# A change to a kernel

A Trainium2 kernel in Tile. Each change is traced through the code before it is run; then its result is given, and at the end why.

## The inputs

From the reference program:

~~~python
D_MODEL = 1024
BATCH = 1
SEQ = 512
DEPTH = 1
MIX_WIDTH = D_MODEL // 2
N_BRANCH = 4
EPS = 1e-6
RWKV_HEAD_DIM = 64
RWKV_HEADS = MIX_WIDTH // RWKV_HEAD_DIM
RWKV_DECAY_LORA = 64
RWKV_A_LORA = 64
RWKV_G_LORA = 128
RWKV_DECAY_SCALE = 0.6065306597
RWKV_GN_EPS = 64e-5
GLA_HEADS = 4
GLA_DK = MIX_WIDTH // 2
GLA_DV = MIX_WIDTH
GLA_GATE_LORA = 16
GLA_TAU = 16.0
GLA_CHUNK = 16
MLSTM_HEADS = 4
MLSTM_DQK = MIX_WIDTH // 2
MLSTM_DV = MIX_WIDTH
MLSTM_CONV = 4
MLSTM_CHUNK = 64
SSD_HEADS = 8
SSD_HEAD_DIM = MIX_WIDTH // SSD_HEADS
SSD_GROUPS = 2
SSD_HPG = SSD_HEADS // SSD_GROUPS
SSD_STATE = 128
SSD_CONV = 4
SSD_CHUNK = 128
SSD_CONV_DIM = MIX_WIDTH + 2 * SSD_GROUPS * SSD_STATE
D_FF = 2816
FFN_CONV = 3
RWKV_IN = 3 * MIX_WIDTH + RWKV_DECAY_LORA + RWKV_A_LORA + RWKV_G_LORA
GLA_IN = 2 * GLA_DK + 2 * GLA_DV + GLA_GATE_LORA
MLSTM_IN = 2 * MLSTM_DQK + 2 * MLSTM_DV + 2 * MLSTM_HEADS
SSD_IN = MIX_WIDTH + SSD_CONV_DIM + SSD_HEADS
GATE_IN = N_BRANCH * D_MODEL
~~~

The reference program's inputs, by name, type and shape:

~~~text
x: float32 [1, 512, 1024]
mix_norm_g: float32 [1, 1024]
w_in: float32 [1, 1024, 10528]
rwkv_mu: float32 [1, 1792]
rwkv_w0: float32 [1, 512]
rwkv_w_up: float32 [1, 64, 512]
rwkv_a0: float32 [1, 512]
rwkv_a_up: float32 [1, 64, 512]
rwkv_g_up: float32 [1, 128, 512]
rwkv_k_k: float32 [1, 512]
rwkv_k_a: float32 [1, 512]
rwkv_r_k: float32 [1, 8, 64]
rwkv_gn_g: float32 [1, 512]
rwkv_gn_b: float32 [1, 512]
gla_f_up: float32 [1, 16, 256]
gla_f_bias: float32 [1, 256]
gla_norm_g: float32 [1, 128]
mlstm_conv_w: float32 [1, 4, 512]
mlstm_conv_b: float32 [1, 512]
mlstm_i_bias: float32 [1, 4]
mlstm_f_bias: float32 [1, 4]
mlstm_norm_g: float32 [1, 512]
ssd_conv_w: float32 [1, 4, 1024]
ssd_conv_b: float32 [1, 1024]
ssd_dt_bias: float32 [1, 8]
ssd_a_log: float32 [1, 8]
ssd_d: float32 [1, 8]
ssd_norm_g: float32 [1, 512]
branch_proj: float32 [1, 4, 512, 1024]
w_out: float32 [1, 1024, 1024]
ffn_norm_g: float32 [1, 1024]
ffn_up: float32 [1, 1024, 5632]
ffn_conv_w: float32 [1, 3, 5632]
ffn_conv_b: float32 [1, 5632]
ffn_down: float32 [1, 2816, 1024]
final_norm_g: float32 [1024]
~~~

## The kernel

This version passes the check below. Parts that the changes do not touch are left out, as marked.

~~~python
from contextlib import ExitStack
import numpy as np
import concourse.bass as bass
import concourse.tile as tile
from concourse import mybir
from concourse._compat import with_exitstack
F32 = mybir.dt.float32
F32R = mybir.dt.float32r
AF = mybir.ActivationFunctionType
ALU = mybir.AluOpType
PSUM = bass.MemoryType.PSUM
DRAM = bass.MemoryType.DRAM
P = 128
T = 512
D = 1024
KD = D // P
MIX = 512
D_FF = 2816
NF = D_FF // P
EPS = 1e-6
GN_EPS = 64e-5
DECAY = 0.6065306597
FA, FB, FC, FD, FG = 0, 1792, 3344, 4888, 6432
HD = 64
C = 64
NCH = T // C
NB = T // P
TAPS = {}
PARTS = None
NW, NWG, NWR = 15, 24, 10
def _head_cols(base, hf, j):
    heads = (4 * hf + j, 4 * hf + 2 + j)
    return np.concatenate([base + h * HD + np.arange(HD) for h in heads])
def _perm():
    return np.concatenate([_head_cols(0, hf, j) for hf in range(2) for j in range(2)])
# ... lines 36 to 39 left out
    for hf in range(2):
# ... lines 41 to 60 left out
FM = _fm_order()
FM_NAMES = list(FM)
FM_AT = {n: i for i, n in enumerate(FM_NAMES)}
TM_COLS = {"gv": FB + 512, "sz": FD, "mv": FC + 512}
TM_AT = {n: 4 * i for i, n in enumerate(TM_COLS)}
_PF = [("mu", 14), ("w0", 4), ("a0", 4), ("kk", 4), ("ka", 4), ("rk", 4), ("gng", 4), ("gnb", 4),
       ("glb", 2), ("glg", 1), ("mcw", 16), ("mcb", 4), ("mng", 4), ("scw", 32), ("scb", 8), ("sng", 4),
       ("fcw", 132), ("fcb", 44), ("smb", 1), ("sma", 1)]
PF_AT, _n = {}, 0
for _name, _k in _PF:
    PF_AT[_name] = _n
    _n += _k
NPF = _n
def _consts():
    s = np.arange(P)[:, None]
    t = np.arange(P)[None, :]
    ident = (s == t).astype(np.float32)
    causal = (s <= t).astype(np.float32)
    bd32 = causal * (s // 32 == t // 32)
    s6, t6 = np.arange(P)[:, None] % 64, np.arange(64)[None, :]
    inc, st = (s6 <= t6).astype(np.float32), (s6 < t6).astype(np.float32)
    maskz = np.concatenate([inc, st, st, inc], axis=1)
    i2 = (s6 == t6).astype(np.float32)
    ob = np.stack([(np.arange(P) < 64), (np.arange(P) >= 64)], axis=1).astype(np.float32)
    return np.ascontiguousarray(np.concatenate([ident, causal, bd32, maskz, i2, ob], axis=1, dtype=np.float32))
_CW = [("ident", 128), ("causal", 128), ("bd32", 128), ("maskz", 256), ("i2", 64), ("ob", 2)]
# ... lines 87 to 90 left out
NC_ = _n
# ... lines 92 to 96 left out
    small = np.zeros((D, P), np.float32)
# ... lines 98 to 103 left out
    wo = f["w_out"][0].reshape(4, 2, P, 2, 512).transpose(3, 0, 2, 1, 4).reshape(8, P, D)
    up = f["ffn_up"][0].reshape(KD, P, 2, NF, P).transpose(3, 2, 1, 0, 4).reshape(2 * NF, P, D)
    dn = f["ffn_down"][0].reshape(NF // 2, 2, P, 2, 512).transpose(3, 0, 2, 1, 4).reshape(NF, P, D)
    pm = _perm()
# ... lines 108 to 116 left out
    rk = f["rwkv_r_k"][0].reshape(-1)
    pf = np.concatenate([
        np.stack(mus, 1), cols(f["rwkv_w0"][0][pm]), cols(f["rwkv_a0"][0][pm]), cols(f["rwkv_k_k"][0][pm]),
        cols(f["rwkv_k_a"][0][pm]), cols(rk[pm]), cols(f["rwkv_gn_g"][0]), cols(f["rwkv_gn_b"][0]),
        cols(f["gla_f_bias"][0]), cols(f["gla_norm_g"][0]),
        np.concatenate([cols(f["mlstm_conv_w"][0][k]) for k in range(4)], 1), cols(f["mlstm_conv_b"][0]), cols(f["mlstm_norm_g"][0]),
        np.concatenate([cols(f["ssd_conv_w"][0][k]) for k in range(4)], 1), cols(f["ssd_conv_b"][0]), cols(f["ssd_norm_g"][0]),
        np.concatenate([cols(f["ffn_conv_w"][0][k]) for k in range(3)], 1), cols(f["ffn_conv_b"][0]), smb, sma], axis=1)
    wau = np.concatenate([f["rwkv_w_up"][0][:, pm], f["rwkv_a_up"][0][:, pm]], axis=0)
    gup = f["rwkv_g_up"][0]
    fup = f["gla_f_up"][0]
# ... lines 128 to 132 left out
def kernel_body(ctx: ExitStack, tc: tile.TileContext, A, out):
    nc = tc.nc
    V, S, G, PE = nc.vector, nc.scalar, nc.gpsimd, nc.tensor
    def on(p):
        return PARTS is None or p in PARTS
    def tap(name, ap):
        if name in TAPS:
            nc.sync.dma_start(TAPS[name], ap)
    cp = ctx.enter_context(tc.tile_pool(name="cp", bufs=1))
    wp = ctx.enter_context(tc.tile_pool(name="wp", bufs=1))
    psd = ctx.enter_context(tc.tile_pool(name="psd", bufs=4, space=PSUM))
    psm = ctx.enter_context(tc.tile_pool(name="psm", bufs=4, space=PSUM))
    dr = ctx.enter_context(tc.tile_pool(name="dr", bufs=1, space=DRAM))
    def pd():
        return psd.tile([P, T], F32, tag="d", name="psd")
    def pm():
        return psm.tile([P, T], F32, tag="m", name="psm")
    cst = cp.tile([P, NC_], F32, name="cst")
    pf = cp.tile([P, NPF], F32, name="pf")
    K = {n: cst[:, a:b] for n, (a, b) in C_AT.items()}
    ident = K["ident"]
    def col(name, i=0, lo=0, hi=P):
        return pf[lo:hi, PF_AT[name] + i:PF_AT[name] + i + 1]
    def split_w(src):
        raw = wp.tile([P, D], F32, tag="raw", name="raw", bufs=2)
        nc.sync.dma_start(raw, src)
        parts = []
        for h in range(2):
            hi = wp.tile([P, 512], F32R, tag="hi", name="hi", bufs=3)
            lo = wp.tile([P, 512], F32R, tag="lo", name="lo", bufs=3)
            hs = slice(512 * h, 512 * h + 512)
            with tc.high_priority(400):
                S.copy(hi, raw[:, hs])
                V.tensor_tensor(lo, raw[:, hs], hi.bitcast(F32), op=ALU.subtract)
            parts.append((hi, lo))
        return parts
    def mm3(ps, lh, ll, rh, rl, first, last):
        PE.matmul(ps, lh, rh, start=first, stop=False)
        PE.matmul(ps, lh, rl, start=False, stop=False)
        PE.matmul(ps, ll, rh, start=False, stop=last)
    x_v = A["x"].rearrange("(b p) d -> p b d", p=P)
    mhalf = cp.tile([P, 32], F32, name="mhalf")
    V.memset(mhalf, -0.5)
    one = cp.tile([P, 1], F32, name="one")
    V.memset(one, 1.0)
    def rpow(dst, src, scale, eps):
        w = src.shape[-1]
        V.tensor_scalar(dst, src, scalar1=scale, scalar2=eps, op0=ALU.mult, op1=ALU.add)
        G.tensor_tensor(dst, dst, mhalf[0:dst.shape[0], 0:w], op=ALU.pow)
    def split_fm(hi, lo, ps):
        S.copy(hi, ps)
        V.tensor_tensor(lo, ps, hi.bitcast(F32), op=ALU.subtract)
    uh = cp.tile([P, KD, T], F32R, name="uh")
    ul = cp.tile([P, KD, T], F32R, name="ul")
    def norm_T(xt, gb, b, pool, dh, dl):
        sq = pool.tile([P, D], F32, tag="sq", name="sq", bufs=1)
        ss = pool.tile([P, 1], F32, tag="ss", name="ss", bufs=2)
        S.activation(sq, xt, AF.Square, accum_out=ss)
        rpow(ss, ss, 1.0 / D, EPS)
        un = pool.tile([P, D], F32, tag="un", name="un", bufs=2)
        V.scalar_tensor_tensor(un, xt, ss, gb, op0=ALU.mult, op1=ALU.mult)
        for q in range(2):
            ps = pm()
# ... lines 196 to 200 left out
    np_ = p0.enter_context(tc.tile_pool(name="np", bufs=1))
    xt = np_.tile([P, NB, D], F32, name="xt")
    nc.sync.dma_start(xt[:, 0], x_v[:, 0])
    g1 = np_.tile([P, D], F32, name="g1")
# ... lines 205 to 214 left out
    mx = ExitStack()
    mp = mx.enter_context(tc.tile_pool(name="mp", bufs=1))
    def fm(name):
        w = split_w(A["wfm"][FM_AT[name]])
        ps = pd()
        for k in range(KD):
            hi, lo = w[k // 4]
            ks = slice((k % 4) * P, (k % 4 + 1) * P)
            mm3(ps, hi[:, ks], lo[:, ks], uh[:, k], ul[:, k], k == 0, k == KD - 1)
        return ps
    def tm(name):
        pss = [pd() for _ in range(NB)]
        for q in range(4):
            w = split_w(A["wtm"][TM_AT[name] + q])
            for kk in range(2):
                hi, lo = w[kk]
                k = 2 * q + kk
                first, last = k == 0, k == KD - 1
                for b in range(NB):
                    bs = slice(b * P, (b + 1) * P)
                    PE.matmul(pss[b], uh[:, k, bs], hi, start=first, stop=False)
                    PE.matmul(pss[b], uh[:, k, bs], lo, start=False, stop=False)
                    PE.matmul(pss[b], ul[:, k, bs], hi, start=False, stop=last)
        return pss
    wpool = [mp, NW]
    def t2(pool=None):
        pl, n = pool or wpool
        return pl.tile([P, T], F32, tag="w", name="w", bufs=n)
    def resets(n):
        m = t2()
        G.memset(m, 1.0)
        G.memset(m[:, 0:T:n], 0.0)
        return m
    wau = mp.tile([P, 512], F32, name="wau")
    nc.scalar.dma_start(wau, A["wau"])
    gup = mp.tile([P, 512], F32, name="gup")
    nc.scalar.dma_start(gup, A["gup"])
    fup = mp.tile([16, 256], F32, name="fup")
    nc.scalar.dma_start(fup, A["fup"])
    dskip = mp.tile([P, 8], F32, name="dskip")
    nc.scalar.dma_start(dskip, A["gvec"][3 * D:3 * D + 8].partition_broadcast(P))
    V.tensor_scalar(dskip, dskip, scalar1=0.5, scalar2=None, op0=ALU.mult)
    omu = mp.tile([P, 14], F32, name="omu")
    V.tensor_scalar(omu, pf[:, PF_AT["mu"]:PF_AT["mu"] + 14], scalar1=-1.0, scalar2=1.0, op0=ALU.mult, op1=ALU.add)
    hwa = mp.tile([P, 8], F32, name="hwa")
    V.tensor_scalar(hwa, pf[:, PF_AT["w0"]:PF_AT["w0"] + 8], scalar1=0.5, scalar2=None, op0=ALU.mult)
    oka = mp.tile([P, 4], F32, name="oka")
    V.tensor_scalar(oka, pf[:, PF_AT["ka"]:PF_AT["ka"] + 4], scalar1=-1.0, scalar2=1.0, op0=ALU.mult, op1=ALU.add)
    hng = mp.tile([P, 5], F32, name="hng")
    V.tensor_scalar(hng[:, 0:1], col("glg"), scalar1=0.5, scalar2=None, op0=ALU.mult)
    V.tensor_scalar(hng[:, 1:5], pf[:, PF_AT["mng"]:PF_AT["mng"] + 4], scalar1=0.5, scalar2=None, op0=ALU.mult)
    rkb = mp.tile([P, 4, HD], F32, name="rkb")
    V.tensor_copy(rkb, pf[:, PF_AT["rk"]:PF_AT["rk"] + 4].unsqueeze(2).to_broadcast([P, 4, HD]))
    merged = [None] * KD
    def out_tiles(i):
        oh = mp.tile([P, 4, T], F32R, tag="oh", name=f"oh{i}", bufs=1)
        ol = mp.tile([P, 4, T], F32R, tag="ol", name=f"ol{i}", bufs=1)
        return oh, ol
    def emit_out(name, os_):
        oh, ol = out_tiles(name)
        for j in range(4):
            S.copy(oh[:, j], os_[j])
            G.tensor_tensor(ol[:, j], os_[j], oh[:, j].bitcast(F32), op=ALU.subtract)
        tap(name + "oh", oh.bitcast(F32))
        tap(name + "ol", ol.bitcast(F32))
        return oh, ol
    def branch(i, oh, ol, kind, mh=None, ml=None):
        w = None
        for j in range(KD):
            if j % 2 == 0:
                w = split_w(A["bp"][i * 4 + j // 2])
            pg = fm(f"gt{i * 8 + j}")
            th = t2()
            S.activation(th, pg, AF.Tanh, scale=0.5)
            ps = pd()
            bh, bl = w[j % 2]
            for k in range(4):
                cs = slice(k * P, (k + 1) * P)
                mm3(ps, bh[:, cs], bl[:, cs], oh[:, k], ol[:, k], k == 0, k == 3)
            if kind == "first":
                merged[j] = mp.tile([P, T], F32, tag="mg", name=f"mg{j}", bufs=KD)
                V.scalar_tensor_tensor(merged[j], th, 1.0, ps, op0=ALU.add, op1=ALU.mult)
            else:
                V.scalar_tensor_tensor(th, th, 1.0, ps, op0=ALU.add, op1=ALU.mult)
                if kind == "mid":
                    G.tensor_tensor(merged[j], merged[j], th, op=ALU.add)
                else:
                    G.tensor_tensor(th, merged[j], th, op=ALU.add)
                    S.copy(mh[:, j], th)
                    G.tensor_tensor(ml[:, j], th, mh[:, j].bitcast(F32), op=ALU.subtract)
    def shift(ps, mi):
        y = t2()
        S.activation(y, ps, AF.Identity, scale=omu[:, mi:mi + 1])
        V.scalar_tensor_tensor(y[:, 1:T], ps[:, 0:T - 1], col("mu", mi), y[:, 1:T], op0=ALU.mult, op1=ALU.add)
        return y
    def rwkv_lo():
        wa = mp.tile([P, T], F32, name="wa")
        ps = fm("wa")
        S.activation(wa, ps, AF.Identity, scale=omu[:, 0:1])
        V.scalar_tensor_tensor(wa[:, 1:T], ps[:, 0:T - 1], col("mu", 0), wa[:, 1:T], op0=ALU.mult, op1=ALU.add)
        S.activation(wa[0:64], wa[0:64], AF.Tanh)
        sg = mp.tile([P, T], F32, name="sg")
        ps = fm("gl")
        S.activation(sg, ps, AF.Identity, scale=omu[:, 1:2])
        V.scalar_tensor_tensor(sg[:, 1:T], ps[:, 0:T - 1], col("mu", 1), sg[:, 1:T], op0=ALU.mult, op1=ALU.add)
        S.activation(sg, sg, AF.Tanh, scale=0.5)
        V.tensor_scalar(sg, sg, scalar1=0.5, scalar2=0.5, op0=ALU.mult, op1=ALU.add)
        return wa, sg
    def rwkv_proj(hf):
        m0 = 2 + 6 * hf
        jt = lambda j: 2 * hf + j
        ks = [shift(fm(f"k{hf}{j}"), m0 + j) for j in range(2)]
        psn = pm()
        for j in range(2):
            sq = t2()
            S.activation(sq, ks[j], AF.Square, scale=col("kk", jt(j)))
            for b in range(NB):
                PE.matmul(psn[:, j * 8 + b:j * 8 + b + 5:4], sq[:, b * P:(b + 1) * P], K["ob"], start=True, stop=True)
        nn = mp.tile([P, 16], F32, tag="nn", name="nn", bufs=1)
        V.tensor_scalar(nn, psn[:, 0:16], scalar1=1e-24, scalar2=None, op0=ALU.max)
        G.tensor_tensor(nn, nn, mhalf[:, 0:16], op=ALU.pow)
        pst = pm()
        PE.transpose(pst[0:16, 0:P], nn, ident)
        nt = mp.tile([16, P], F32, tag="nt", name="nt", bufs=2)
        V.tensor_copy(nt, pst[0:16, 0:P])
        nd = dr.tile([2, 2, T], F32, name=f"nd{hf}")
        nc.sync.dma_start(nd.rearrange("j h (b t) -> (j h b) t", b=NB), nt)
        nb = [t2(), t2()]
        for j in range(2):
            for h2 in range(2):
                nc.sync.dma_start(nb[j][64 * h2:64 * h2 + 64], nd[j, h2, :].partition_broadcast(64))
        rs = [shift(fm(f"r{hf}{j}"), m0 + 2 + j) for j in range(2)]
        vs = []
        for j in range(2):
            ps = fm(f"v{hf}{j}")
            y = t2()
            S.activation(y, ps, AF.Identity, scale=omu[:, m0 + 4 + j:m0 + 5 + j])
            V.scalar_tensor_tensor(y[:, 1:T], ps[:, 0:T - 1], col("mu", m0 + 4 + j), y[:, 1:T], op0=ALU.mult, op1=ALU.add)
            vs.append(y)
        return ks, rs, vs, nb
    def rwkv_half(hf, wa, sg, os_, ks, rs, vs, nb):
        m0 = 2 + 6 * hf
        jt = lambda j: 2 * hf + j
        UV = [None] * NCH
        for pr in range(NCH // 2):
# ... lines 360 to 362 left out
            for par in range(2):
                c = 2 * pr + par
                UV[c] = rp.tile([P, 4, HD], F32, tag="uv", name=f"uv{hf}{c}", bufs=8)
                rr = slice(64 * par, 64 * par + 64)
                S.copy(UV[c][rr].rearrange("p a b -> p (a b)"), psv[rr, 0:256])
        bks, krs, rks = [], [], []
        Dk = rp.tile([P, 2, NCH], F32, tag="Dk", name="Dk", bufs=2)
        rs64 = resets(C)
        for j in range(2):
            jj = jt(j)
            js = slice(jj * P, (jj + 1) * P)
            psw = pm()
            PE.matmul(psw, wau[0:64, js], wa[0:64, :], start=True, stop=True)
            lw = t2()
            S.activation(lw, psw, AF.Tanh, scale=0.5, bias=hwa[:, jj:jj + 1])
            V.tensor_scalar(lw, lw, scalar1=-0.5 * DECAY, scalar2=-0.5 * DECAY, op0=ALU.mult, op1=ALU.add)
            cc = lw
            V.tensor_tensor_scan(cc, data0=rs64, data1=lw, initial=0.0, op0=ALU.mult, op1=ALU.add)
            E3 = t2()
# ... lines 382 to 384 left out
            S.activation(E2, cc, AF.Exp, scale=-1.0)
            psa = pm()
            PE.matmul(psa, wau[64:128, js], wa[64:128, :], start=True, stop=True)
            at = t2()
# ... lines 389 to 396 left out
            bk = rp.tile([P, NCH, P], F32, tag="b4", name="bk", bufs=3)
# ... lines 398 to 401 left out
            kr = rp.tile([P, NCH, 3, C], F32, tag="kr", name="kr", bufs=2)
# ... lines 403 to 415 left out
        for h2 in range(2):
            psb = pm()
            for j in range(2):
                PE.matmul(psb[64 * j:64 * j + 64, :], rkb[64 * h2:64 * h2 + 64, jt(j), :], rks[j][64 * h2:64 * h2 + 64, :], start=True, stop=True)
# ... lines 420 to 422 left out
        lr = dr.tile([64, 32, 64], F32, name=f"lr{hf}")
        zms, GA = [], [None] * NCH
        for pr in range(NCH // 2):
            zm = rp.tile([P, 2, 2, 384], F32, tag="zm", name=f"zm{hf}{pr}", bufs=4)
# ... lines 427 to 444 left out
            for par in range(2):
                c = 2 * pr + par
                a = 64 if par == 0 else 0
                cs = 4 * (par * 4 + pr)
                nc.sync.dma_start(lr[:, cs:cs + 4, :].rearrange("s (j x) t -> s j (x t)", j=2), zm[a:a + 64, par, :, 128:256])
                vr = slice(64 - a, 128 - a)
                psa = pm()
                GA[c] = rp.tile([P, 2, 2, HD], F32, tag="ga", name=f"ga{hf}{c}", bufs=8)
                for h2 in range(2):
                    orow = slice(64 - 64 * h2, 128 - 64 * h2)
                    for j in range(2):
                        o = 128 + 64 * h2
                        PE.matmul(psa[orow, j * HD:(j + 1) * HD], zm[vr, par, j, o:o + 64], UV[c][vr, 2 * h2 + j], start=True, stop=True)
                    S.copy(GA[c][orow, h2].rearrange("p a b -> p (a b)"), psa[orow, 0:128])
                    if c == 0:
                        G.memset(GA[c][64 * h2:64 * h2 + 64, h2], 0.0)
            zms.append(zm)
        Ls = rp.tile([P, 32, 32], F32, tag="b4", name="Ls", bufs=3)
        for i in range(2):
            nc.sync.dma_start(Ls[32 * i:32 * i + 32], lr[32 * i:32 * i + 32, :, 32 * i:32 * i + 32].rearrange("s u t -> u s t"))
        M = rp.tile([P, 32, 32], F32, tag="b4", name="Mi", bufs=3)
        Ls, M = Ls[0:64], M[0:64]
        Mf = M.rearrange("p a b -> p (a b)")
        tmpf = rp.tile([64, 256], F32, tag="Mt", name="Mt", bufs=1)
# ... lines 469 to 477 left out
        mnd = dr.tile([64, 32, 32], F32, name=f"mnd{hf}")
        mtd = dr.tile([64, 32, 32], F32, name=f"mtd{hf}")
        nc.sync.dma_start(mnd, M)
        nc.sync.dma_start(mtd, Ls)
        MT = rp.tile([P, 16, 64], F32, tag="MT", name="MT", bufs=1)
        MN = t2().rearrange("p (u t) -> p u t", u=16)
        G.memset(MT, 0.0)
        for par in range(2):
# ... lines 486 to 495 left out
        for par in range(2):
# ... lines 497 to 507 left out
        Yt = rp.tile([P, NCH, 2, HD], F32, tag="b4", name="Yt", bufs=3)
        for c in range(NCH):
            pr, par = c // 2, c % 2
            a = 64 if par == 0 else 0
            ur = slice(a, a + 64)
            zm, uv, ga = zms[pr], UV[c], GA[c]
            psx = pm()
            x4 = psx.rearrange("p (u t) -> p u t", t=HD)
            for h2 in range(2):
                for j in range(2):
                    PE.matmul(x4[ur, 2 * h2 + j], krs[j][:, c, 2 - 2 * h2], ga[:, h2, j], start=True, stop=True)
            xs = rp.tile([P, 256], F32, tag="xs", name="xs", bufs=2)
            V.tensor_scalar(xs[ur], psx[ur, 0:256], scalar1=-1.0, scalar2=None, op0=ALU.mult)
            for h2 in range(2):
                for j in range(2):
                    PE.matmul(x4[ur, 4 + 2 * h2 + j], MT[ur, pr * 4 + j * 2 + h2, :], xs[ur, (2 * h2 + j) * HD:(2 * h2 + j + 1) * HD], start=True, stop=True)
            V.tensor_copy(uv[ur].rearrange("p a b -> p (a b)"), psx[ur, 256:512])
            for h2 in range(2):
# ... lines 526 to 528 left out
                for j in range(2):
                    js = slice(j * HD, (j + 1) * HD)
                    lz = zm[:, par, j, 0:128] if h2 == 0 else zm[:, par, j, 256:384]
                    if c:
                        ri = krs[j][rr, c, 0:2] if h2 == 0 else krs[j][rr, c, 1:3]
                        PE.matmul(psy[:, js], ri.rearrange("p a b -> p (a b)"), ga[rr, h2, j], start=True, stop=False)
                    PE.matmul(psy[:, js], lz, uv[:, 2 * h2 + j], start=(c == 0), stop=True)
                if c < NCH - 1:
                    V.tensor_tensor(GA[c + 1][rr, h2], psy[rr, 0:128].rearrange("p (j v) -> p j v", j=2),
                                    Dk[rr, :, c:c + 1].to_broadcast([64, 2, HD]), op=ALU.mult)
                S.copy(Yt[yr, c].rearrange("p a b -> p (a b)"), psy[yr, 0:128])
        tap(f"Yt{hf}", Yt)
        m1 = rp.tile([P, 16], F32, tag="gm", name="gm", bufs=1)
        Yv = Yt.rearrange("p c j v -> p (c j) v")
        V.tensor_reduce(m1, Yv, axis=mybir.AxisListType.X, op=ALU.add)
        V.tensor_scalar(m1, m1, scalar1=1.0 / HD, scalar2=None, op0=ALU.mult)
        V.tensor_tensor(Yv, Yv, m1.unsqueeze(2).to_broadcast([P, 16, HD]), op=ALU.subtract)
        sq = rp.tile([P, 16, HD], F32, tag="b4", name="gsq", bufs=3)
        S.activation(sq, Yv, AF.Square)
        v1 = rp.tile([P, 16], F32, tag="gv", name="gv", bufs=1)
        V.tensor_reduce(v1, sq, axis=mybir.AxisListType.X, op=ALU.add)
        rpow(v1, v1, 1.0 / HD, GN_EPS)
        V.tensor_tensor(Yv, Yv, v1.unsqueeze(2).to_broadcast([P, 16, HD]), op=ALU.mult)
        o2 = [t2(), t2()]
        for q in range(2):
# ... lines 554 to 560 left out
        for h2 in range(2):
            jn = 2 * hf + h2
            psg = pm()
            PE.matmul(psg, gup[:, jn * P:(jn + 1) * P], sg, start=True, stop=True)
            G.tensor_tensor(o2[h2], o2[h2], bvs[h2], op=ALU.add)
            V.tensor_tensor(o2[h2], o2[h2], psg, op=ALU.mult)
            os_[jn] = o2[h2]
    smt = mp.tile([P, T], F32, name="smt")
    lsg = mp.tile([P, T], F32, name="lsg")
    def small():
        w = split_w(A["wsm"][0])
        ps = pd()
        for k in range(KD):
            hi, lo = w[k // 4]
            ks = slice((k % 4) * P, (k % 4 + 1) * P)
            mm3(ps, hi[:, ks], lo[:, ks], uh[:, k], ul[:, k], k == 0, k == KD - 1)
        S.activation(smt, ps, AF.Identity, bias=col("smb"))
        ab = t2()
        S.activation(ab, ps, AF.Abs, bias=col("smb"))
        S.activation(ab, ab, AF.Exp, scale=-1.0)
        S.activation(lsg, ab, AF.Ln, bias=one)
    def gla():
        qs, ks, E = [], [], []
        for p in range(2):
            ps = pm()
            PE.matmul(ps, fup[:, p * P:(p + 1) * P], smt[0:16, :], start=True, stop=True)
# ... lines 587 to 600 left out
        for p in range(2):
# ... lines 602 to 614 left out
            dk = mp.tile([P, 16], F32, tag="gdk", name="gdk", bufs=2)
# ... lines 616 to 628 left out
            U = [t2() for _ in range(4)]
# ... lines 630 to 642 left out
            for h2 in range(2):
# ... lines 644 to 662 left out
                o = t2()
# ... lines 664 to 671 left out
        rn = mp.tile([P, 16], F32, tag="grn", name="grn", bufs=1)
# ... lines 673 to 682 left out
    def row_bcast(rn, n, name):
        pst = pm()
        PE.transpose(pst[0:4 * n, 0:P], rn, ident)
        nt = mp.tile([4 * n, P], F32, tag="nt", name="nt", bufs=2)
        V.tensor_copy(nt, pst[0:4 * n, 0:P])
        nd = dr.tile([n, T], F32, name=name)
# ... lines 689 to 695 left out
    def conv4(ps, w, b, n, i):
        y = t2()
        S.activation(y, ps, AF.Identity, scale=col(w, 3 * n + i), bias=col(b, i))
        for k in range(3):
            d = 3 - k
            V.scalar_tensor_tensor(y[:, d:T], ps[:, 0:T - d], col(w, k * n + i), y[:, d:T], op0=ALU.mult, op1=ALU.add)
        th = t2()
        S.activation(th, y, AF.Tanh, scale=0.5)
        V.scalar_tensor_tensor(y, th, 1.0, y, op0=ALU.add, op1=ALU.mult)
        return y
    def mlstm():
        q = [conv4(fm(f"mq{i}"), "mcw", "mcb", 4, i) for i in range(4)]
        fr = slice(64, 68)
        lf, B, g, M = t2(), t2(), t2(), t2()
        V.scalar_tensor_tensor(lf[fr], smt[fr], 0.0, lsg[fr], op0=ALU.min, op1=ALU.subtract)
        ones = t2()
        G.memset(ones, 1.0)
        V.tensor_tensor_scan(B[fr], data0=ones[fr], data1=lf[fr], initial=0.0, op0=ALU.mult, op1=ALU.add)
        S.copy(g[fr], smt[32:36])
        V.tensor_tensor(g[fr], g[fr], B[fr], op=ALU.subtract)
        V.tensor_tensor_scan(M[fr], data0=g[fr], data1=g[fr], initial=0.0, op0=ALU.max, op1=ALU.max)
        V.tensor_tensor(lf[fr], B[fr], M[fr], op=ALU.add)
        V.tensor_scalar(lf[fr], lf[fr], scalar1=-80.0, scalar2=None, op0=ALU.max)
        S.activation(lf[fr], lf[fr], AF.Exp, scale=-1.0)
        md = dr.tile([4, T], F32, name="md")
        nc.sync.dma_start(md, M[fr])
        Mb = []
        for h in range(4):
            mb = t2((ro, NWR))
# ... lines 725 to 730 left out
        gt = mp.tile([P, NB, 8], F32, tag="mgt", name="mgt", bufs=1)
# ... lines 732 to 734 left out
        for b in range(NB):
            v = mp.tile([P, 4, P + 1], F32, tag="w", name="mv", bufs=NW)
# ... lines 737 to 740 left out
        for h in range(4):
# ... lines 742 to 754 left out
            st = mp.tile([P, NB, 2], F32, tag="mst", name="mst", bufs=2)
# ... lines 756 to 778 left out
    def ssd(sp):
        sr = slice(96, 104)
        X = [conv4(fm(f"sx{i}"), "scw", "scb", 8, i) for i in range(8)]
        Bs, Cs = X[4:6], X[6:8]
        dt, ah = t2(), t2()
        V.scalar_tensor_tensor(dt[sr], smt[sr], 0.0, lsg[sr], op0=ALU.max, op1=ALU.add)
        ea = mp.tile([P, 1], F32, name="ea")
        S.activation(ea, col("sma"), AF.Exp)
        V.tensor_scalar(ah[sr], dt[sr], scalar1=ea[sr], scalar2=-1.0, op0=ALU.mult, op1=ALU.mult)
        rs = resets(P)
        V.tensor_tensor_scan(rs[sr], data0=rs[sr], data1=ah[sr], initial=0.0, op0=ALU.mult, op1=ALU.add)
        ah = rs
        ad = dr.tile([8, T], F32, name="ad")
# ... lines 792 to 797 left out
        tk = mp.tile([P, NB, 2, 8], F32, tag="stk", name="stk", bufs=1)
# ... lines 799 to 808 left out
        for b in range(NB):
            bs = slice(b * P, (b + 1) * P)
            ahb = sp.tile([P, 8, P], F32, tag="sab", name="sab", bufs=2)
            nc.sync.dma_start(ahb, ad[:, bs].partition_broadcast(P))
            dtk, atk = tk[:, b, 0], tk[:, b, 1]
            f = mp.tile([P, 5, 8], F32, tag="sf", name="sf", bufs=2)
# ... lines 815 to 838 left out
            Bt = sp.tile([P, 2, P], F32, tag="sbt", name="sbt", bufs=2)
# ... lines 840 to 882 left out
    small()
    outs = {}
    gp_ctx = ExitStack()
    gp = gp_ctx.enter_context(tc.tile_pool(name="gp", bufs=1))
    wpool[:] = [gp, NWG]
    if on("g"):
        outs["g"] = emit_out("g", gla())
    if on("s"):
        o_s = ssd(gp)
    if on("out"):
        branch(1, *outs["g"], "first")
    if on("s"):
        outs["s"] = emit_out("s", o_s)
    wpool[:] = [mp, NW]
    gp_ctx.close()
    rp_ctx = ExitStack()
    rp = rp_ctx.enter_context(tc.tile_pool(name="rp", bufs=1, reuse_waits="tile"))
    if on("r"):
        o_r = [None] * 4
        wa, sg = rwkv_lo()
        pj = rwkv_proj(0)
        rwkv_half(0, wa, sg, o_r, *pj)
        pj = rwkv_proj(1)
    if on("out"):
        branch(3, *outs["s"], "mid")
    if on("r"):
        rwkv_half(1, wa, sg, o_r, *pj)
        outs["r"] = emit_out("r", o_r)
    rp_ctx.close()
    mo_ctx = ExitStack()
    mo = mo_ctx.enter_context(tc.tile_pool(name="mo", bufs=1, side="right", reuse_waits="tile"))
    mh = mo.tile([P, KD, T], F32R, name="mh")
    ml = mo.tile([P, KD, T], F32R, name="ml")
    ro_ctx = ExitStack()
    ro = ro_ctx.enter_context(tc.tile_pool(name="ro", bufs=1, side="right", reuse_waits="tile"))
    if on("m"):
        o_m = mlstm()
    if on("out"):
        branch(0, *outs["r"], "mid")
    if on("m"):
        outs["m"] = emit_out("m", o_m)
    if not on("out"):
        return
    branch(2, *outs["m"], "last", mh, ml)
    ro_ctx.close()
    mx.close()
    hx = ExitStack()
    hp = ctx.enter_context(tc.tile_pool(name="hp", bufs=1, reuse_waits="tile"))
    h2 = hp.tile([P, NB, D], F32, name="h2")
    gb2 = hp.tile([P, D], F32, name="gb2")
    nc.sync.dma_start(gb2, A["gvec"][D:2 * D].partition_broadcast(P))
    gb3 = hp.tile([P, D], F32, name="gb3")
    nc.sync.dma_start(gb3, A["gvec"][2 * D:3 * D].partition_broadcast(P))
    op = hx.enter_context(tc.tile_pool(name="op", bufs=1, reuse_waits="tile"))
    woh = op.tile([P, 16, 512], F32R, name="woh")
    wol = op.tile([P, 16, 512], F32R, name="wol")
    for i in range(8):
        raw = wp.tile([P, D], F32, tag="raw", name="raw", bufs=2)
        nc.sync.dma_start(raw, A["wo"][i])
        r2 = raw.rearrange("p (k c) -> p k c", c=512)
        S.copy(woh[:, 2 * i:2 * i + 2], r2)
        V.tensor_tensor(wol[:, 2 * i:2 * i + 2], r2, woh[:, 2 * i:2 * i + 2].bitcast(F32), op=ALU.subtract)
    for b in range(NB):
        bs = slice(b * P, (b + 1) * P)
        xr = op.tile([P, D], F32, tag="xr", name="xr", bufs=2)
# ... lines 948 to 961 left out
    fp = ctx.enter_context(tc.tile_pool(name="fp", bufs=1, reuse_waits="tile"))
    ah = fp.tile([P, NF, T], F32R, name="ah")
    al = fp.tile([P, NF, T], F32R, name="al")
    def conv3(i, j):
        w = split_w(A["up"][2 * i + j])
        ps = pd()
# ... lines 968 to 972 left out
        y = fp.tile([P, T], F32, tag="y", name="y", bufs=6)
        S.activation(y, ps, AF.Identity, scale=col("fcw", 2 * 44 + n), bias=col("fcb", n))
# ... lines 975 to 982 left out
        G.tensor_tensor(yv, yg, yv, op=ALU.mult)
# ... lines 984 to 1000 left out
    for b in range(NB):
        sq = fp.tile([P, D], F32, tag="sq", name="sq", bufs=2)
        ss = fp.tile([P, 1], F32, tag="ss", name="ss", bufs=4)
# ... lines 1004 to 1007 left out
def kernel(**inputs):
# ... lines 1009 to 1013 left out
    for name, a in packed.items():
        arrays[f"in_{name}_dram"] = a
        aps[name] = nc.dram_tensor(f"in_{name}_dram", a.shape, mybir.dt.from_np(a.dtype), kind="ExternalInput").ap()
    out = nc.dram_tensor("out_0_dram", (1, T, D), F32, kind="ExternalOutput").ap()
# ... lines 1018 to 1022 left out
~~~

## The check

Each version is built for the chip and then run in the instruction-level simulator with its race detector on. The run must end, and the outputs must be finite and agree with the reference within bounds. A version can fail by a data race, a semaphore race, a deadlock, NaN or inf, wrong values, a read of memory that it has not written, or a refusal by the build. The simulator fills memory that was never written with NaN and refuses most reads of bytes that still belong to an earlier tile. Tile gives a tile its slot at its first write; tiles of one tag take their slots in the order in which the code first writes them, while other ready work may be reordered; a deadlock over slots is found when the kernel is built.

## Change 1, to the kernel above

~~~diff
--- before.py
+++ after.py
@@ -27,7 +27,7 @@
 NB = T // P
 TAPS = {}
 PARTS = None
-NW, NWG, NWR = 15, 24, 10
+NW, NWG, NWS, NWM, NTH = 14, 15, 22, 21, 2
 def _head_cols(base, hf, j):
     heads = (4 * hf + j, 4 * hf + 2 + j)
     return np.concatenate([base + h * HD + np.arange(HD) for h in heads])
@@ -212,8 +212,7 @@
     p0.close()
     tap("uh", uh.bitcast(F32))
     tap("ul", ul.bitcast(F32))
-    mx = ExitStack()
-    mp = mx.enter_context(tc.tile_pool(name="mp", bufs=1))
+    mp = ctx.enter_context(tc.tile_pool(name="mp", bufs=1))
     def fm(name):
         w = split_w(A["wfm"][FM_AT[name]])
         ps = pd()
@@ -245,12 +244,6 @@
         G.memset(m, 1.0)
         G.memset(m[:, 0:T:n], 0.0)
         return m
-    wau = mp.tile([P, 512], F32, name="wau")
-    nc.scalar.dma_start(wau, A["wau"])
-    gup = mp.tile([P, 512], F32, name="gup")
-    nc.scalar.dma_start(gup, A["gup"])
-    fup = mp.tile([16, 256], F32, name="fup")
-    nc.scalar.dma_start(fup, A["fup"])
     dskip = mp.tile([P, 8], F32, name="dskip")
     nc.scalar.dma_start(dskip, A["gvec"][3 * D:3 * D + 8].partition_broadcast(P))
     V.tensor_scalar(dskip, dskip, scalar1=0.5, scalar2=None, op0=ALU.mult)
@@ -263,12 +256,12 @@
     hng = mp.tile([P, 5], F32, name="hng")
     V.tensor_scalar(hng[:, 0:1], col("glg"), scalar1=0.5, scalar2=None, op0=ALU.mult)
     V.tensor_scalar(hng[:, 1:5], pf[:, PF_AT["mng"]:PF_AT["mng"] + 4], scalar1=0.5, scalar2=None, op0=ALU.mult)
-    rkb = mp.tile([P, 4, HD], F32, name="rkb")
-    V.tensor_copy(rkb, pf[:, PF_AT["rk"]:PF_AT["rk"] + 4].unsqueeze(2).to_broadcast([P, 4, HD]))
     merged = [None] * KD
+    def ob():
+        return mp.tile([P, T], F32, tag="ob", name="ob", bufs=4)
     def out_tiles(i):
-        oh = mp.tile([P, 4, T], F32R, tag="oh", name=f"oh{i}", bufs=1)
-        ol = mp.tile([P, 4, T], F32R, tag="ol", name=f"ol{i}", bufs=1)
+        oh = br.tile([P, 4, T], F32R, tag="oh", name=f"oh{i}", bufs=1)
+        ol = br.tile([P, 4, T], F32R, tag="ol", name=f"ol{i}", bufs=1)
         return oh, ol
     def emit_out(name, os_):
         oh, ol = out_tiles(name)
@@ -284,7 +277,7 @@
             if j % 2 == 0:
                 w = split_w(A["bp"][i * 4 + j // 2])
             pg = fm(f"gt{i * 8 + j}")
-            th = t2()
+            th = br.tile([P, T], F32, tag="th", name="th", bufs=NTH)
             S.activation(th, pg, AF.Tanh, scale=0.5)
             ps = pd()
             bh, bl = w[j % 2]
@@ -292,7 +285,7 @@
                 cs = slice(k * P, (k + 1) * P)
                 mm3(ps, bh[:, cs], bl[:, cs], oh[:, k], ol[:, k], k == 0, k == 3)
             if kind == "first":
-                merged[j] = mp.tile([P, T], F32, tag="mg", name=f"mg{j}", bufs=KD)
+                merged[j] = br.tile([P, T], F32, tag="mg", name=f"mg{j}", bufs=KD)
                 V.scalar_tensor_tensor(merged[j], th, 1.0, ps, op0=ALU.add, op1=ALU.mult)
             else:
                 V.scalar_tensor_tensor(th, th, 1.0, ps, op0=ALU.add, op1=ALU.mult)
@@ -307,13 +300,23 @@
         S.activation(y, ps, AF.Identity, scale=omu[:, mi:mi + 1])
         V.scalar_tensor_tensor(y[:, 1:T], ps[:, 0:T - 1], col("mu", mi), y[:, 1:T], op0=ALU.mult, op1=ALU.add)
         return y
+    rs64, W = [None], {}
     def rwkv_lo():
-        wa = mp.tile([P, T], F32, name="wa")
+        rs64[0] = rp.tile([P, T], F32, name="rs64")
+        G.memset(rs64[0], 1.0)
+        G.memset(rs64[0][:, 0:T:C], 0.0)
+        W["wau"] = rp.tile([P, 512], F32, name="wau")
+        nc.scalar.dma_start(W["wau"], A["wau"])
+        W["gup"] = rp.tile([P, 512], F32, name="gup")
+        nc.scalar.dma_start(W["gup"], A["gup"])
+        W["rkb"] = rp.tile([P, 4, HD], F32, name="rkb")
+        V.tensor_copy(W["rkb"], pf[:, PF_AT["rk"]:PF_AT["rk"] + 4].unsqueeze(2).to_broadcast([P, 4, HD]))
+        wa = rp.tile([P, T], F32, name="wa")
         ps = fm("wa")
         S.activation(wa, ps, AF.Identity, scale=omu[:, 0:1])
         V.scalar_tensor_tensor(wa[:, 1:T], ps[:, 0:T - 1], col("mu", 0), wa[:, 1:T], op0=ALU.mult, op1=ALU.add)
         S.activation(wa[0:64], wa[0:64], AF.Tanh)
-        sg = mp.tile([P, T], F32, name="sg")
+        sg = rp.tile([P, T], F32, name="sg")
         ps = fm("gl")
         S.activation(sg, ps, AF.Identity, scale=omu[:, 1:2])
         V.scalar_tensor_tensor(sg[:, 1:T], ps[:, 0:T - 1], col("mu", 1), sg[:, 1:T], op0=ALU.mult, op1=ALU.add)
@@ -352,6 +355,7 @@
             V.scalar_tensor_tensor(y[:, 1:T], ps[:, 0:T - 1], col("mu", m0 + 4 + j), y[:, 1:T], op0=ALU.mult, op1=ALU.add)
             vs.append(y)
         return ks, rs, vs, nb
+    last_pe = [None]
     def rwkv_half(hf, wa, sg, os_, ks, rs, vs, nb):
         m0 = 2 + 6 * hf
         jt = lambda j: 2 * hf + j
@@ -367,24 +371,25 @@
                 S.copy(UV[c][rr].rearrange("p a b -> p (a b)"), psv[rr, 0:256])
         bks, krs, rks = [], [], []
         Dk = rp.tile([P, 2, NCH], F32, tag="Dk", name="Dk", bufs=2)
-        rs64 = resets(C)
         for j in range(2):
             jj = jt(j)
             js = slice(jj * P, (jj + 1) * P)
             psw = pm()
-            PE.matmul(psw, wau[0:64, js], wa[0:64, :], start=True, stop=True)
+            with tc.issue_after(last_pe[0]) if last_pe[0] is not None else ExitStack():
+                PE.matmul(psw, W["wau"][0:64, js], wa[0:64, :], start=True, stop=True)
             lw = t2()
             S.activation(lw, psw, AF.Tanh, scale=0.5, bias=hwa[:, jj:jj + 1])
             V.tensor_scalar(lw, lw, scalar1=-0.5 * DECAY, scalar2=-0.5 * DECAY, op0=ALU.mult, op1=ALU.add)
             cc = lw
-            V.tensor_tensor_scan(cc, data0=rs64, data1=lw, initial=0.0, op0=ALU.mult, op1=ALU.add)
+            V.tensor_tensor_scan(cc, data0=rs64[0], data1=lw, initial=0.0, op0=ALU.mult, op1=ALU.add)
             E3 = t2()
             S.activation(E3, cc, AF.Exp)
             V.tensor_copy(Dk[:, j], E3[:, C - 1:T:C])
             E2 = cc
             S.activation(E2, cc, AF.Exp, scale=-1.0)
             psa = pm()
-            PE.matmul(psa, wau[64:128, js], wa[64:128, :], start=True, stop=True)
+            with tc.issue_after(last_pe[0]) if last_pe[0] is not None else ExitStack():
+                PE.matmul(psa, W["wau"][64:128, js], wa[64:128, :], start=True, stop=True)
             at = t2()
             S.activation(at, psa, AF.Tanh, scale=0.5, bias=hwa[:, 4 + jj:5 + jj])
             V.tensor_scalar(at, at, scalar1=0.5, scalar2=0.5, op0=ALU.mult, op1=ALU.add)
@@ -416,7 +421,7 @@
         for h2 in range(2):
             psb = pm()
             for j in range(2):
-                PE.matmul(psb[64 * j:64 * j + 64, :], rkb[64 * h2:64 * h2 + 64, jt(j), :], rks[j][64 * h2:64 * h2 + 64, :], start=True, stop=True)
+                PE.matmul(psb[64 * j:64 * j + 64, :], W["rkb"][64 * h2:64 * h2 + 64, jt(j), :], rks[j][64 * h2:64 * h2 + 64, :], start=True, stop=True)
             bv = t2()
             V.tensor_tensor(bv, psb, vs[h2], op=ALU.mult)
             bvs.append(bv)
@@ -447,17 +452,6 @@
                 a = 64 if par == 0 else 0
                 cs = 4 * (par * 4 + pr)
                 nc.sync.dma_start(lr[:, cs:cs + 4, :].rearrange("s (j x) t -> s j (x t)", j=2), zm[a:a + 64, par, :, 128:256])
-                vr = slice(64 - a, 128 - a)
-                psa = pm()
-                GA[c] = rp.tile([P, 2, 2, HD], F32, tag="ga", name=f"ga{hf}{c}", bufs=8)
-                for h2 in range(2):
-                    orow = slice(64 - 64 * h2, 128 - 64 * h2)
-                    for j in range(2):
-                        o = 128 + 64 * h2
-                        PE.matmul(psa[orow, j * HD:(j + 1) * HD], zm[vr, par, j, o:o + 64], UV[c][vr, 2 * h2 + j], start=True, stop=True)
-                    S.copy(GA[c][orow, h2].rearrange("p a b -> p (a b)"), psa[orow, 0:128])
-                    if c == 0:
-                        G.memset(GA[c][64 * h2:64 * h2 + 64, h2], 0.0)
             zms.append(zm)
         Ls = rp.tile([P, 32, 32], F32, tag="b4", name="Ls", bufs=3)
         for i in range(2):
@@ -506,10 +500,27 @@
                 PE.matmul(p2[a:a + 32, u], Y2[a + 32:a + 64, u], MT[a + 32:a + 64, u, 32:64], start=True, stop=True)
             S.activation(MT[a:a + 32, :, 32:64], p2[a:a + 32], AF.Copy, scale=-1.0)
         Yt = rp.tile([P, NCH, 2, HD], F32, tag="b4", name="Yt", bufs=3)
+        def make_ga(c):
+            pr, par = c // 2, c % 2
+            a = 64 if par == 0 else 0
+            vr = slice(64 - a, 128 - a)
+            psa = pm()
+            GA[c] = rp.tile([P, 2, 2, HD], F32, tag="ga", name=f"ga{hf}{c}", bufs=3)
+            for h2 in range(2):
+                orow = slice(64 - 64 * h2, 128 - 64 * h2)
+                for j in range(2):
+                    o = 128 + 64 * h2
+                    PE.matmul(psa[orow, j * HD:(j + 1) * HD], zms[pr][vr, par, j, o:o + 64], UV[c][vr, 2 * h2 + j], start=True, stop=True)
+                S.copy(GA[c][orow, h2].rearrange("p a b -> p (a b)"), psa[orow, 0:128])
+                if c == 0:
+                    G.memset(GA[c][64 * h2:64 * h2 + 64, h2], 0.0)
+        make_ga(0)
         for c in range(NCH):
             pr, par = c // 2, c % 2
             a = 64 if par == 0 else 0
             ur = slice(a, a + 64)
+            if c < NCH - 1:
+                make_ga(c + 1)
             zm, uv, ga = zms[pr], UV[c], GA[c]
             psx = pm()
             x4 = psx.rearrange("p (u t) -> p u t", t=HD)
@@ -532,7 +543,7 @@
                     if c:
                         ri = krs[j][rr, c, 0:2] if h2 == 0 else krs[j][rr, c, 1:3]
                         PE.matmul(psy[:, js], ri.rearrange("p a b -> p (a b)"), ga[rr, h2, j], start=True, stop=False)
-                    PE.matmul(psy[:, js], lz, uv[:, 2 * h2 + j], start=(c == 0), stop=True)
+                    last_pe[0] = PE.matmul(psy[:, js], lz, uv[:, 2 * h2 + j], start=(c == 0), stop=True).ins
                 if c < NCH - 1:
                     V.tensor_tensor(GA[c + 1][rr, h2], psy[rr, 0:128].rearrange("p (j v) -> p j v", j=2),
                                     Dk[rr, :, c:c + 1].to_broadcast([64, 2, HD]), op=ALU.mult)
@@ -549,7 +560,7 @@
         V.tensor_reduce(v1, sq, axis=mybir.AxisListType.X, op=ALU.add)
         rpow(v1, v1, 1.0 / HD, GN_EPS)
         V.tensor_tensor(Yv, Yv, v1.unsqueeze(2).to_broadcast([P, 16, HD]), op=ALU.mult)
-        o2 = [t2(), t2()]
+        o2 = [ob(), ob()]
         for q in range(2):
             ps = pm()
             for c in range(4):
@@ -561,10 +572,12 @@
         for h2 in range(2):
             jn = 2 * hf + h2
             psg = pm()
-            PE.matmul(psg, gup[:, jn * P:(jn + 1) * P], sg, start=True, stop=True)
+            PE.matmul(psg, W["gup"][:, jn * P:(jn + 1) * P], sg, start=True, stop=True)
             G.tensor_tensor(o2[h2], o2[h2], bvs[h2], op=ALU.add)
             V.tensor_tensor(o2[h2], o2[h2], psg, op=ALU.mult)
             os_[jn] = o2[h2]
+    fup = mp.tile([16, 256], F32, name="fup")
+    nc.scalar.dma_start(fup, A["fup"])
     smt = mp.tile([P, T], F32, name="smt")
     lsg = mp.tile([P, T], F32, name="lsg")
     def small():
@@ -660,7 +673,7 @@
                         b0, c0 = (n - 1) // 4, (n - 1) % 4
                         cs = slice(32 * n, 32 * n + 32)
                         PE.matmul(pso[:, cs], U[c0][rr, b0 * P:(b0 + 1) * P], qb[rr, cs], start=False, stop=(ci == 3))
-                o = t2()
+                o = ob()
                 S.copy(o, pso)
                 os_.append(o)
         psq = pm()
@@ -693,8 +706,8 @@
             nc.sync.dma_start(r, nd[h].partition_broadcast(P))
             res.append(r)
         return res
-    def conv4(ps, w, b, n, i):
-        y = t2()
+    def conv4(ps, w, b, n, i, pool=None):
+        y = t2(pool)
         S.activation(y, ps, AF.Identity, scale=col(w, 3 * n + i), bias=col(b, i))
         for k in range(3):
             d = 3 - k
@@ -721,7 +734,7 @@
         nc.sync.dma_start(md, M[fr])
         Mb = []
         for h in range(4):
-            mb = t2((ro, NWR))
+            mb = t2()
             nc.sync.dma_start(mb, md[h].partition_broadcast(P))
             Mb.append(mb)
         pst = pm()
@@ -733,7 +746,7 @@
         pv = tm("mv")
         vt = []
         for b in range(NB):
-            v = mp.tile([P, 4, P + 1], F32, tag="w", name="mv", bufs=NW)
+            v = pM.tile([P, 4, P + 1], F32, tag="w", name="mv", bufs=NWM)
             S.copy(v[:, :, 0:P], pv[b].rearrange("p (h v) -> p h v", h=4))
             G.memset(v[:, :, P:P + 1], 1.0)
             vt.append(v)
@@ -880,60 +893,71 @@
             S.activation(o, ps, AF.Copy, scale=col("sng", i))
             os_.append(o)
         return os_
-    small()
     outs = {}
-    gp_ctx = ExitStack()
-    gp = gp_ctx.enter_context(tc.tile_pool(name="gp", bufs=1))
-    wpool[:] = [gp, NWG]
-    if on("g"):
-        outs["g"] = emit_out("g", gla())
-    if on("s"):
-        o_s = ssd(gp)
-    if on("out"):
-        branch(1, *outs["g"], "first")
-    if on("s"):
-        outs["s"] = emit_out("s", o_s)
-    wpool[:] = [mp, NW]
-    gp_ctx.close()
-    rp_ctx = ExitStack()
-    rp = rp_ctx.enter_context(tc.tile_pool(name="rp", bufs=1, reuse_waits="tile"))
+    def region(name, n, **kw):
+        c = ExitStack()
+        p = c.enter_context(tc.tile_pool(name=name, bufs=1, reuse_waits="tile", **kw))
+        wpool[:] = [p, n]
+        return c
+    rp_ctx = region("rp", NW)
+    rp = wpool[0]
+    o_r = [None] * 4
     if on("r"):
-        o_r = [None] * 4
         wa, sg = rwkv_lo()
         pj = rwkv_proj(0)
         rwkv_half(0, wa, sg, o_r, *pj)
+    cA = region("gA", NWG, side="right")
+    small()
+    if on("g"):
+        o_g = gla()
+    cA.close()
+    br_ctx = region("br", 0, side="right")
+    br = wpool[0]
+    if on("g"):
+        outs["g"] = emit_out("g", o_g)
+    wpool[:] = [rp, NW]
+    if on("r"):
         pj = rwkv_proj(1)
+        rwkv_half(1, wa, sg, o_r, *pj)
     if on("out"):
-        branch(3, *outs["s"], "mid")
+        branch(1, *outs["g"], "first")
     if on("r"):
-        rwkv_half(1, wa, sg, o_r, *pj)
         outs["r"] = emit_out("r", o_r)
     rp_ctx.close()
-    mo_ctx = ExitStack()
-    mo = mo_ctx.enter_context(tc.tile_pool(name="mo", bufs=1, side="right", reuse_waits="tile"))
-    mh = mo.tile([P, KD, T], F32R, name="mh")
-    ml = mo.tile([P, KD, T], F32R, name="ml")
-    ro_ctx = ExitStack()
-    ro = ro_ctx.enter_context(tc.tile_pool(name="ro", bufs=1, side="right", reuse_waits="tile"))
+    cS = region("pS", NWS)
+    pS = wpool[0]
+    if on("s"):
+        o_s = ssd(pS)
+    if on("out"):
+        branch(0, *outs["r"], "mid")
+    if on("s"):
+        outs["s"] = emit_out("s", o_s)
+    cS.close()
+    cM = region("pM", NWM, side="right")
+    pM = wpool[0]
     if on("m"):
         o_m = mlstm()
     if on("out"):
-        branch(0, *outs["r"], "mid")
+        branch(3, *outs["s"], "mid")
     if on("m"):
         outs["m"] = emit_out("m", o_m)
+    cM.close()
     if not on("out"):
         return
+    mo_ctx = ExitStack()
+    mo = mo_ctx.enter_context(tc.tile_pool(name="mo", bufs=1, reuse_waits="tile"))
+    mh = mo.tile([P, KD, T], F32R, name="mh")
+    ml = mo.tile([P, KD, T], F32R, name="ml")
     branch(2, *outs["m"], "last", mh, ml)
-    ro_ctx.close()
-    mx.close()
+    br_ctx.close()
     hx = ExitStack()
-    hp = ctx.enter_context(tc.tile_pool(name="hp", bufs=1, reuse_waits="tile"))
+    hp = ctx.enter_context(tc.tile_pool(name="hp", bufs=1, side="right", reuse_waits="tile"))
     h2 = hp.tile([P, NB, D], F32, name="h2")
     gb2 = hp.tile([P, D], F32, name="gb2")
     nc.sync.dma_start(gb2, A["gvec"][D:2 * D].partition_broadcast(P))
     gb3 = hp.tile([P, D], F32, name="gb3")
     nc.sync.dma_start(gb3, A["gvec"][2 * D:3 * D].partition_broadcast(P))
-    op = hx.enter_context(tc.tile_pool(name="op", bufs=1, reuse_waits="tile"))
+    op = hx.enter_context(tc.tile_pool(name="op", bufs=1, side="right", reuse_waits="tile"))
     woh = op.tile([P, 16, 512], F32R, name="woh")
     wol = op.tile([P, 16, 512], F32R, name="wol")
     for i in range(8):
~~~

### Trace

1. Hunks in order.
- Constants: `NW` 15→14, `NWG` 24→15; new `NWS`, `NWM`, `NTH`; `NWR` removed.
- `mp` moves to `ctx`; `wau`, `gup`, `fup`, `rkb` leave the early part of `mp`.
- New `ob()`: tag "ob" in `mp`, `bufs=4`. `oh`/`ol`, `th`, `merged` move to pool `br`.
- `rwkv_lo` fills `rs64`, `W`, `wa`, `sg` in `rp`.
- `rwkv_half`: two matmuls under `issue_after`; `GA` built by `make_ga` inside the chunk loop, tag "ga" 8→3; `o2` from `ob()`; `last_pe` recorded.
- `gla`: `o = ob()`. `conv4` gains `pool`. `mlstm`: `mb` from `t2()`, `v` from `pM`.
- The driver is reordered: r half 0, small, gla, emit g, r half 1, branch 1, emit r, ssd, branch 0, and so on. Tail pools `hp` and `op` move to the right side.

2. Names. `NWR` had its use in `t2((ro, NWR))`, which becomes `t2()`. `br`, `rp`, `pM` are closure names bound in `kernel_body` before the calls: `rp = wpool[0]` precedes `rwkv_lo()`, `br = wpool[0]` precedes the first `emit_out`, and `pM = wpool[0]` precedes `mlstm()`. `ob` the function does not disturb `K["ob"]`, which is a string key. Names close.

3. Written before read: `W["wau"]`, `W["gup"]` by DMA, `W["rkb"]` by `V.tensor_copy`, `rs64[0]` by two G memsets, all before `rwkv_half(0)`. `fup` is loaded before `gla`. `smt`/`lsg` are written by `small()` before `gla`, `ssd` and `mlstm`; the r part reads neither. All of these stay in open pools until their last read. Legal engines: G touches SBUF only.

4. `make_ga`. Does the read of `UV[c][vr]` meet the solved values? c=0: a=64, `vr`=0:64, while the loop writes `uv[ur]`, 64:128. c=1: a=0, `vr`=64:128, `ur`=0:64. Halves are disjoint, so the moved read sees V either way. At c, `make_ga(c + 1)` writes `GA[c+1][orow, h2]` before psy's product writes `GA[c + 1][rr, h2]`; live tiles are c and c+1, with 3 slots. c=7 makes none. Line 526's `rr` is left out, but its use is unchanged. PSUM tag "m" has 4 slots; psa is emptied by two S copies before psx's chain needs more, so it turns over.

5. `issue_after(last_pe[0])`. In half 0 the value at trace time is None, so an empty `ExitStack` is used. In half 1 it is the c=7 matmul of half 0, earlier in the code; the edge points backward and adds no cycle.

6. Tag "ob", by hand. First writes in code order:
- `rwkv_half(0, ...)`: `o2 = [ob(), ob()]`, tiles r0, r1, slots 0 and 1; then `os_[jn] = o2[h2]` with jn=0,1 puts them in `o_r`.
- `gla()`: p=0 h2=0,1 give g0, g1, slots 2 and 3; p=1 gives g2, g3, written by `S.copy(o, pso)`.
- `rwkv_half(1, ...)`: r2, r3.

Question: which slot does g2 get? It needs r0, r1, g0 or g1 released.

7. Release of r0 and r1. Their last reader is `outs["r"] = emit_out("r", o_r)`, through `S.copy(oh[:, j], os_[j])` and `G.tensor_tensor(ol[:, j], os_[j], ...)`. That call stands after gla, after emit g and after half 1. Could the scheduler pull those reads forward? They write a tile of tag "oh", `bufs=1`, whose first write comes after that of `outs["g"]`'s tile in the same tag. The g tile is released only after `branch(1, *outs["g"], "first")`, which reads `oh[:, k]` for k 0..3, all four heads, including those of g2 and g3. So r0's release waits on g2.

8. Release of g0 and g1. Part of gla's tail is left out (lines 673 to 682). The shown lines have `os_.append(o)` for four heads, then `psq = pm()` and a shared `rn` of [P, 16] after the loop; `emit_out("g", o_g)` consumes the list. If g0 and g1 are what is emitted, they need "oh", which could be given to g early, and their reads would then release them. Does the emission of g0 wait for g2? `rn` is 16 columns, 4 heads by 4 blocks, and is allocated after the loop, as `row_bcast(rn, n, ...)` transposes all `4 * n` columns at once. A head's normalization therefore takes a statistic over all four heads, g2 and g3 among them. Any normalizing read or write of g0 waits for g2.

9. Cycle: g2 needs a slot of "ob"; r0, r1 hold theirs until emit r, behind g's `oh`, behind g2; g0, g1 hold theirs until normalization, behind g2. Six tiles must be live where four exist. Before the change, these outputs came from "w" pools of 15 and 24 slots, and half 0 did not share a pool with gla. No schedule avoids this, since one tag's first writes keep code order.

10. Space, in bytes, at the widest shown point (`rp` and a right pool open). cp 2824+1164+128+4=4120; uh, ul 32768; wp 8192+6144+6144=20480; mp about 15520 (ob 8192, smt and lsg 4096, fup 1024, nt 1024, small tiles). rp: w 28672, uv 8192, b4 12288, kr 12288, zm 24576, MT 4096, Mt 1024, xs 2048, ga 3072, new constants and wa, sg 11264, small 256: 107776. Sum 180664. With gA 30720: 211384. With br (oh, ol 16384, mg 16384, th 4096) 36864: 217528. The Trainium skill's SBUF page puts trn2 at about 208 KiB usable, 212992, after the descriptor scratch. So br beside rp stands 4536 over that approximate figure. This is a second danger at build, resting on where the builder draws the limit and when it lays out the pools.

11. Other places. `mo` on the left with `br` on the right, after `cM.close()`: 72888+32768+36864, room. Whether `mo_ctx` closes before the tail is left out. `outs["m"]` lives in `br`, open until `br_ctx.close()`. `o_s` is read by emit s before `cS.close()`. In mlstm, `v` and `t2()` share tag "w" in `pM` with the same `NWM`.

12. Weighing. The slot cycle of steps 6 to 9 holds on every schedule and is met when gla's third head asks for its tile, before `br` is first written. The space excess is near a limit known only approximately, and would be a refusal instead. No race or wrong value was found before these. The forecast is that the build reports a deadlock over the slots of "ob".

Verdict before the run: it deadlocks (chance of passing: 4 in 100).

### Result

The version was refused by the build.

~~~text
ValueError: Not enough space for pool "br" with 36 kb per partition, max_allocated=0 in MemoryType.SB. There was 31.28125 kb per partition left
  Pool allocated at kernel.py:899
  line 1043, in kernel: kernel_body(tc, aps, out[0])
~~~

## Trying a fix

Step 10 found this: "br" needs 36 kb, 31.28125 kb is left, so 4.71875 kb is missing beside `rp`. Steps 6 to 9 add the cycle on four "ob" slots. Using `rp`'s "w" slots for all six outputs frees 8 kb and mends both.

~~~diff
--- before.py
+++ after.py
@@ -258,6 +258,4 @@
     V.tensor_scalar(hng[:, 1:5], pf[:, PF_AT["mng"]:PF_AT["mng"] + 4], scalar1=0.5, scalar2=None, op0=ALU.mult)
     merged = [None] * KD
-    def ob():
-        return mp.tile([P, T], F32, tag="ob", name="ob", bufs=4)
     def out_tiles(i):
         oh = br.tile([P, 4, T], F32R, tag="oh", name=f"oh{i}", bufs=1)
@@ -561,5 +559,5 @@
         rpow(v1, v1, 1.0 / HD, GN_EPS)
         V.tensor_tensor(Yv, Yv, v1.unsqueeze(2).to_broadcast([P, 16, HD]), op=ALU.mult)
-        o2 = [ob(), ob()]
+        o2 = [t2(), t2()]
         for q in range(2):
             ps = pm()
@@ -674,5 +672,5 @@
                         cs = slice(32 * n, 32 * n + 32)
                         PE.matmul(pso[:, cs], U[c0][rr, b0 * P:(b0 + 1) * P], qb[rr, cs], start=False, stop=(ci == 3))
-                o = ob()
+                o = t2((rp, NW))
                 S.copy(o, pso)
                 os_.append(o)
~~~

Dropping "ob" leaves 39.28125 kb for the 36 kb of "br". At `gla`, two RWKV and four GLA outputs hold six of 14 "w" slots; `emit_out("g", o_g)` frees four before `rwkv_proj(1)`. Half 1 then has 12, as the passing version had beside `rs64` and two outputs. New risks are slots in left-out lines, `NWG` at 15, and the tail pools beside a now permanent `mp`. Chance of passing: 66 in 100.

The patched version passed the check.

The pass confirms that the space fault is cured. It does not show the slot cycle, which rests on `gla`'s left-out tail and went with the same patch; the patched version was not run on a chip. "all six outputs" counts those held at `gla`; with half 1's pair, eight now use "w". Given up is the separate "ob" tag, so later "w" tiles may wait for `emit_out`. `fup` could also move into `gA`.

## Why change 1 failed

The rule is the message's: a pool needs its whole size free beside every pool open with it. `rp_ctx.close()` comes only after the emit of r, so `br` opens beside `rp`. Before the change `oh`, `ol` and `merged` already lay in `mp`, which also held "w" and was open beside `rp`. In the printed lines the change adds "ob" (8192 bytes) and "th" (4096) there, while "ga" gives back 5120 and `rs64` takes about what the dropped "w" slot frees. The patch takes back the 8192.

For the slot cycle, which no run showed, the rule is that first writes of one tag keep code order, so a tile must not find every slot of its tag held for a reader that waits for that tile or a later one.

On a chip. The build refuses this version, so no program exists and nothing reaches a chip.

The trace in hindsight. Step 10 had the cause: `br` beside `rp`, 4536 bytes over, against the message's 4832; the 296 between lie in padding, unprinted tiles or the exact limit. Step 12 then ranked it below the slot cycle, assuming without a check that the cycle is "met when gla's third head asks for its tile, before `br` is first written". A pool is placed whole, whatever its first write; the refusal names the pool, at its allocation, and no slot wait. An overrun of over 4 KiB against the SBUF page's roughly 208 KiB deserved first rank; calling the limit "known only approximately" discounted a figure off by 296 bytes.

The cycle of steps 6 to 9 was not run: the space refusal came first, and part of `gla`'s tail is left out. The printed order of "ob" and "oh" makes it likely, but steps 9 and 12 call it certain on every schedule, where step 8 rests on left-out lines. Step 8's reason is also wrong: `row_bcast` gives each head its own row `nd[h]`, so the statistic is per head; a wait for g2 would come from the shared `rn`, which is transposed whole.

To carry over. When a change adds, enlarges or moves tiles or pools, or keeps a pool open longer, add up every open pool in bytes at each opening; an overrun of several KiB against about 208 KiB should outrank a slot cycle found in the same trace.
